# A change to a kernel

A Trainium2 kernel in raw Bass. Each change is traced through the code before it is run; then its result is given, and at the end why.

## The inputs

From the reference program:

~~~python
D_MODEL = 2048
BATCH = 1
SEQ = 512
DEPTH = 1
DEC_BATCH = 8
DEC_SEQ = 4
PAST_LEN = 2048
PAGE_SIZE = 128
MIX_WIDTH = D_MODEL
MLA_WIDTH = MIX_WIDTH // 2
CMLP_WIDTH = MIX_WIDTH - MLA_WIDTH
V_HEAD = 128
MLA_HEADS = MLA_WIDTH // V_HEAD
QK_NOPE = 128
QK_ROPE = 64
Q_RANK = 512
KV_RANK = 256
CHUNK = 128
CMLP_GW = 128
CMLP_GROUPS = CMLP_WIDTH // CMLP_GW
D_IN = Q_RANK + KV_RANK + QK_ROPE + 2 * CMLP_WIDTH
MEM_LEN = 256
MEM_HEADS = 4
MEM_HD = 128
MEM_INNER = MEM_HEADS * MEM_HD
D_FF = 4 * D_MODEL
Q_BLOCK = 128
ROPE_THETA = 10000.0
EPS = 1e-6
MLA_SCALE = (QK_NOPE + QK_ROPE) ** -0.5
kernel_name = 'hymba_mla_chunkmlp_decoder_step'
~~~

The reference program's inputs, by name, type and shape:

~~~text
x_prompt: float32 [1, 512, 2048]
x_sample: float32 [8, 4, 2048]
cache_kv_latent: float32 [1, 160, 128, 256]
cache_k_rope: float32 [1, 160, 128, 64]
cache_mem_k: float32 [1, 8, 256, 4, 128]
cache_mem_v: float32 [1, 8, 256, 4, 128]
page_table: int32 [8, 16]
mem_prompt: float32 [1, 256, 2048]
norm_mix_g: float32 [1, 2048]
w_in: float32 [1, 2048, 2880]
q_norm_g: float32 [1, 512]
w_q_up: float32 [1, 512, 1536]
kv_norm_g: float32 [1, 256]
w_uk: float32 [1, 256, 8, 128]
w_uv: float32 [1, 256, 8, 128]
v_norm_g: float32 [1, 1024]
w_spatial: float32 [1, 8, 128, 128]
b_spatial: float32 [1, 8, 128]
attn_out_g: float32 [1, 1024]
cmlp_out_g: float32 [1, 1024]
w_out: float32 [1, 2048, 2048]
norm_mem_g: float32 [1, 2048]
mem_in_g: float32 [1, 2048]
w_mem_q: float32 [1, 2048, 512]
w_mem_k: float32 [1, 2048, 512]
w_mem_v: float32 [1, 2048, 512]
w_mem_o: float32 [1, 512, 2048]
norm_ffn_g: float32 [1, 2048]
w_ffn_up: float32 [1, 2048, 8192]
w_ffn_down: float32 [1, 8192, 2048]
final_norm_g: float32 [2048]
~~~

## The kernel

This version passes the check below. Parts that the changes do not touch are left out, as marked.

~~~python
from contextlib import ExitStack
import concourse.bass as bass
from concourse import mybir
F32 = mybir.dt.float32
F32R = mybir.dt.float32r
I32 = mybir.dt.int32
ALU = mybir.AluOpType
ACT = mybir.ActivationFunctionType
AX = mybir.AxisListType.X
P = 128
D = 2048
KD = D // P
NP, NB, TS = 512, 8, 4
NS = NB * TS
TOK = NP + NS
HALF = TOK // 2
HEADS, ROPE, RT = 8, 64, 2
# ... lines 18 to 22 left out
UP_PAIRS, UP_UNITS, UP_TERMS = 32, 128, 7
DOWN_PAIRS, DOWN_OUTS, DOWN_UNITS = 32, 8, 128
FULL, SEVEN = 2, 30
EPS = 1e-6
MLA_SCALE = float((128 + ROPE) ** -0.5)
# ... lines 28 to 31 left out
U_QUP, U_KV, U_OUT, U_MEMQ, U_MEMO, U_FFN = 62, 68, 72, 104, 112, 120
U_SEVEN, U_DOWN = U_FFN + 4 * FULL, U_FFN + UP_UNITS
UNITS = U_FFN + UP_UNITS + DOWN_UNITS
DOWN_ROUNDS = DOWN_PAIRS + DOWN_OUTS - 1
ROUND_PAIRS = [range(max(0, r - DOWN_OUTS + 1), min(DOWN_PAIRS - 1, r) + 1) for r in range(DOWN_ROUNDS)]
ITEMS = [(r, p) for r in range(DOWN_ROUNDS) for p in ROUND_PAIRS[r]]
ROUND_OUT = [r % DOWN_OUTS for r in range(DOWN_ROUNDS)]
# ... lines 39 to 54 stand in the diff
STAT_NO = {s: i for i, s in enumerate(STATS)}
SQ0, ADD0 = {}, {}
_sq = _ad = 0
for _s in STATS:
# ... lines 59 to 61 left out
GAINS = {}
_g = 0
for _s, _n in (("x", 16), ("q", 4), ("kv", 2), ("v", 8), ("a", 8), ("c", 8), ("x2", 16), ("m", 16), ("x3", 16),
               ("x4", 16)):
# ... lines 66 to 68 left out
C_ID, C_ONE, C_COS, C_SIN = 0, 128, 256, 256 + TOK
# ... lines 70 to 76 left out
class Chain:
    def __init__(self, eng, sem):
        self.eng, self.sem, self.n, self.loop = eng, sem, 0, None
# ... lines 80 to 83 left out
    def enter(self, i, per):
        self.base, self.per, self.n0 = self.n, per, self.n
        self.loop, self.n = i * per + self.base, 0
    def leave(self, trips):
# ... lines 88 to 94 stand in the diff
        at_end = [ARENA]
        def place(name, shape, dt, at):
            size = 4
            for s in shape[1:]:
                size *= s
            assert at % 32 == 0 and at + size <= 229344, (name, at, size)
            return nc.alloc_sbuf_tensor_at(name, shape, dt, offset=at)
# ... lines 102 to 108 left out
        def sem(name):
            return ctx.enter_context(nc.semaphore(name))
        RAW = fixed("raw", [P, 4, 8, 128])
        HL = [fixed(f"hl{s}", [P, 2, 8, 128], F32R) for s in range(2)]
        C = fixed("consts_sb", [P, N_CONST])
        G = fixed("gains_sb", [P, N_GAINS])
        ACCA = place("head_square_sum", [P, TOK], F32, ARENA + 13312)
        S_AT = at_end[0]
        RX = fixed("rstd_x", [P, TOK])
        TMP_AT = at_end[0]
        TMP = [fixed(f"square{s}", [P, TOK]) for s in range(2)]
        ACC_AT = at_end[0]
        ACC = fixed("square_sum", [P, TOK])
# ... lines 122 to 134 left out
        HM, HN, HS, HR = HM2[:, 0:4], HN2[:, 0:4], HS2[:, 0:4], HR2[:, 0:4]
# ... lines 136 to 152 left out
        EPSC = fixed("eps", [P, 1])
        WARM = fixed("table_loads", [P, len(STATS) + 1])
        PTAB = fixed("page_ids", [1, NB * PAGES], I32)
        TB = at_end[0]
        T = TOK * 4
        XG = place("xg", [P, 2, KD, TOK], F32R, TB)
        Z = place("z", [P, Z_TILES, TOK], F32, TB + 32 * T)
        X = place("x", [P, KD, TOK], F32, TB + 32 * T)
# ... lines 161 to 173 left out
        Q = place("q_heads", [P, 12, TOK], F32, TB + 60 * T)
        KK = place("k_heads", [P, HEADS, NP], F32, TB + 63552)
        VV = place("v_heads", [P, 4, 1024], F32, TB + 79936)
# ... lines 177 to 217 left out
        def x_raw(i, side, part):
            t0, t1 = ((0, 4), (1, 6))[side]
            if i == 5:
                return [(x_term(5, t0, part), slice(0, HALF)), (x_term(5, t1, part), slice(HALF, TOK))]
# ... lines 222 to 232 left out
        UW = place("up_units", [P, 6, 8, 128], F32, ARENA)
        HLU = [place("hl_sums", [P, 2, 8, 128], F32R, TB + 38 * T), HL[1]]
        HLA = [place(f"hl_blocks{s}", [P, 2, 6, 128], F32R, TB + 32 * T + 6144 * s) for s in range(2)]
        HO = place("hidden_out", [P, 2, TOK], F32, TMP_AT)
# ... lines 237 to 247 stand in the diff
            return HB[i][:, {0: 0, 6: 1, 1: 2}[term], part, :]
        CST = [place("down_out0", [P, 2, TOK], F32, TB + 46 * T),
# ... lines 250 to 257 stand in the diff
        PMK = [place("mem_probs_spread", [P, MH, SPREAD], F32, S_AT + 4608), QMK]
        MS = place("mem_sample_probs", [P, MEM], F32, TB + 133632)
        MOR = place("mem_sample_rows", [P, 128], F32, QAS_AT + 512)
        PSUM = ctx.enter_context(nc.psum_tensor("psum", [P, 8, 512], F32))
        ident, ones = C[:, C_ID:C_ID + 128], C[:, C_ONE:C_ONE + 128]
# ... lines 263 to 270 left out
        ld_w = [sem(f"loaded_unit_slot{s}") for s in range(4)]
        ld_kt = [sem(f"loaded_page_cols{q}") for q in range(4)]
        ld_nat = sem("loaded_page_rows")
        w_hi, w_lo, w_used = sem("unit_hi"), sem("unit_lo"), sem("unit_used")
# ... lines 275 to 277 left out
        sq, added, stat_sum, root, rstd = [sem(n) for n in "squared added squares_summed rooted rstd_ready".split()]
# ... lines 279 to 312 left out
        u_s1, u_s2, u_sum, u_hi, u_lo, u_sum_lo = [
            sem(n) for n in ("up_first_sum up_second_sums up_sums up_blocks_hi up_blocks_lo up_sums_lo").split()]
        u_term, u_copied, u_ev, u_relu, h_sq = [
            sem(n) for n in "up_terms_done up_terms_copied up_evacuated up_relu hidden_squared".split()]
# ... lines 317 to 334 stand in the diff
            def load_unit(n, s, after):
                sp.wait_ge(w_lo, after)
                sp.dma_start(RAW[:, s, :, :], w_stream[bass.ds(n, 1), :, :, :].rearrange("a p b n -> (a p) b n"))\
                    .then_inc(ld_w[s], 16)
            def load_units(first, n):
                with sp.Fori(0, n // 4) as i:
                    for s in range(4):
                        load_unit(i * 4 + (first + s), s, i * 4 + (first + s + 1))
# ... lines 343 to 345 left out
            sp.wait_ge(ld_pg, 16)
            sp.wait_ge(w_used, U_QUP + 1)
# ... lines 348 to 352 left out
            for b in range(NB):
                sp.wait_ge(kt_used, b + 1)
                for q in range(4):
                    if b == 0 and q == 2:
                        sp.wait_ge(w_lo, U_OUT + 2 + 4)
# ... lines 358 to 362 left out
            sp.wait_ge(kt_used, NB + 1)
            load_unit(U_OUT + 2, 2, U_OUT + 3)
            sp.wait_ge(s_cols, NB)
            sp.wait_ge(stat_sum, STAT_NO["a"] + 1)
            load_unit(U_OUT + 3, 3, U_OUT + 4)
            load_units(U_OUT + 4, U_MEMO + 4 - U_OUT - 4)
            sp.wait_ge(w_used, U_MEMO)
            sp.dma_start(CK[:, :, :, :], mem_k_t).then_inc(ld_ck, 16)
            sp.dma_start(CV[:, :, :, :], mem_v_p).then_inc(ld_cv, 16)
# ... lines 372 to 374 left out
            sp.wait_ge(t_out, G_MEMO + KD)
            sp.dma_start(x_keep, X[:, :, :]).then_inc(st_x, 16)
            for n in (U_FFN + 6, U_FFN + 7):
                load_unit(n, n % 4, n + 1)
            def load_up(j, u):
                sp.wait_ge(u_lo, j * 4 + (u + 1))
                sp.dma_start(UW[:, u, :, :], w_stream[bass.ds(j * 4 + (U_SEVEN + u), 1), :, :, :]
                             .rearrange("a p b n -> (a p) b n")).then_inc(ld_u[u], 16)
# ... lines 383 to 445 stand in the diff
            sp.wait_ge(st_y, 16 * KD // 2)
        @block.gpsimd
        def _(pool):
            pool.sem_inc(w_lo, 4)
            def unit_low(i, s):
                pool.wait_ge(w_hi, i * 4 + (s + 1))
                nc.gpsimd.tensor_tensor(HL[s % 2][:, 1, :, :], RAW[:, s, :, :], HL[s % 2][:, 0, :, :].bitcast(F32),
                                        ALU.subtract).then_inc(w_lo, 1)
# ... lines 454 to 459 left out
            pool.wait_ge(w_used, U_KV)
            with pool.Fori(0, NB) as b:
                _, rows_of = nc.values_load_multi_w_load_instructions(
                    PTAB[0:1, bass.ds(b * PAGES, PAGES)], engines=[mybir.EngineType.Pool], min_val=0,
                    max_val=pool_n.shape[0] - 1)
                pool.wait_ge(pvs, b + 1)
                for g in range(PAGES):
                    pool.dma_start(NAT[:, g, :], pool_n[bass.ds(rows_of[g], 1), :, :]
# ... lines 468 to 470 left out
            with pool.Fori(U_OUT // 4 + 1, U_SEVEN // 4) as i:
                for s in range(4):
                    unit_low(i, s)
            pool.wait_ge(st_x, 16)
            for r in range(DOWN_ROUNDS):
                if r in DIRECT:
# ... lines 477 to 484 stand in the diff
            act.dma_start(G[:, :], gains).then_inc(ld_g, 16)
            for c in range(4):
                act.dma_start(X[:, 4 * c:4 * c + 4, :], x_t[:, 4 * c:4 * c + 4, :]).then_inc(ld_x[c], 16)
            act.dma_start(C[:, :], consts).then_inc(ld_c, 16)
            act.dma_start(MR[:, :, :], mem_t).then_inc(ld_m, 16)
            act.dma_start(PTAB[:, :], pages).then_inc(ld_pg, 16)
# ... lines 491 to 493 left out
            def hi(n):
                act.wait_ge(ld_w[n % 4], 16 * (n // 4 + 1))
                if n >= 2:
                    act.wait_ge(w_used, n - 1)
                nc.scalar.copy(HL[n % 2][:, 0, :, :], RAW[:, n % 4, :, :]).then_inc(w_hi, 1)
            def hi_loop(i, k, first, per=4):
                n = first + k
                act.wait_ge(ld_w[n % 4], (i * (per // 4) + (n // 4 + 1)) * 16)
                act.wait_ge(w_used, i * per + (n - 1))
                nc.scalar.copy(HL[n % 2][:, 0, :, :], RAW[:, n % 4, :, :]).then_inc(w_hi, 1)
            def square(name, k, src, w=TOK):
                if k == 0:
                    no = STAT_NO[name]
                    if no:
                        act.wait_ge(stat_sum, no)
                    nc.scalar.activation(ACC[:, 0:w], src, ACT.Square).then_inc(sq, 1)
# ... lines 510 to 514 left out
                nc.scalar.activation(TMP[k % 2][:, 0:w], src, ACT.Square).then_inc(sq, 1)
            def sqrt(name, dst, bank, width, w, free):
                no = STAT_NO[name]
                nc.scalar.activation(WARM[:, no:no + 1], EPSC[:, :], ACT.Sqrt)
                act.wait_ge(stat_sum, STAT_NO[name] + 1)
                for s, v in free:
                    act.wait_ge(s, v)
                if w == TOK:
                    src = PSUM[:, bank:bank + 2, 0:HALF]
                    out = dst[:, :].rearrange("p (a n) -> p a n", a=2)
                else:
                    src, out = PSUM[:, bank, 0:w], dst[:, 0:w]
                nc.scalar.activation(out, src, ACT.Sqrt, bias=EPSC[:, 0:1], scale=1.0 / width).then_inc(root, 1)
# ... lines 528 to 530 left out
            for k in range(KD):
                act.wait_ge(ld_x[k // 4], 16)
                nc.scalar.activation(XG[:, 0, k, :], X[:, k, :], ACT.Copy, scale=G[:, k:k + 1]).then_inc(xg_hi, 1)
# ... lines 534 to 557 left out
            def squares(name, first, n, at):
                for k in range(first, first + n):
                    act.wait_ge(t_out, at + k + 1)
# ... lines 561 to 638 left out
            def head_exp(h):
                act.wait_ge(nb, h + 1)
                for qb in range(4):
                    n = (qb + 1) * 128
                    last = nc.scalar.activation(PR[:, P_AT[qb]:P_AT[qb] + n], PSUM[:, qb, 0:n], ACT.Exp,
                                                bias=HN[:, qb:qb + 1], scale=MLA_SCALE,
# ... lines 645 to 709 left out
            def split_hi(name, first):
                for k in range(KD):
                    act.wait_ge(w_used, first)
                    act.wait_ge(t_out, {"x2": G_MEMQ, "x3": G_FFN}[name])
                    nc.scalar.activation(XG[:, 0, k, :], X[:, k, :], ACT.Copy,
                                         scale=G[:, GAINS[name] + k:GAINS[name] + k + 1]).then_inc(xg_hi, 1)
# ... lines 716 to 748 left out
            no = len(STATS)
# ... lines 750 to 769 left out
            def x3_square(k):
# ... lines 771 to 773 left out
                dst = TMP[k % 2] if k else ACC
                nc.scalar.activation(dst[:, :], X[:, k, :], ACT.Square).then_inc(x3_sq, 1)
            def two(t):
                return t.rearrange("p (a n) -> p a n", a=2)
            def x_blocks_hi(k):
                act.wait_ge(t_out, G_MEMO + k + 1)
                if k >= 12:
                    act.wait_ge(w_used, U_FFN)
                g = G[:, GAINS["x3"] + k:GAINS["x3"] + k + 1]
                for dst, cols in x_raw(k // 2, k % 2, 0):
                    src = X[:, k, cols]
                    last = nc.scalar.activation(dst, two(src) if len(dst.shape) == 3 else src, ACT.Copy, scale=g)
                last.then_inc(x_hi, 1)
            def scaled_block(i):
                k = 2 * i
                return nc.scalar.activation(EV[2 + i % 2][:, :], X[:, k, HALF:TOK], ACT.Copy,
                                            scale=G[:, GAINS["x3"] + k:GAINS["x3"] + k + 1])
# ... lines 791 to 805 left out
            def x_last_hi(i):
                act.wait_ge(z_sum, i + 1)
                nc.scalar.copy(x_term(i, 4, 0), x_last_raw(i)).then_inc(z_hi, 1)
            def up_blocks_hi(j, r):
                act.wait_ge(ld_u[r % 4], (j + (r // 4 + 1)) * 16)
                act.wait_ge(w_used, j * 4 + (U_SEVEN + r - 1))
                nc.scalar.copy(HLA[r % 2][:, 0, :, :], UW[:, r % 4, 2:8, :]).then_inc(u_hi, 1)
            def up_sums_hi(j, r):
                s = r % 2
                act.wait_ge(u_sum, j * 4 + (r + 1))
                nc.scalar.copy(HLU[s][:, 0, :, :], UW[:, 4 + s, :, :]).then_inc(w_hi, 1)
            def hidden_square(j):
                act.wait_ge(u_relu, j * 2 + 2)
                nc.scalar.activation(HO[:, :, :], HO[:, :, :], ACT.Square).then_inc(h_sq, 1)
# ... lines 820 to 831 left out
            for v in range(8):
# ... lines 833 to 841 left out
                if v == 1:
                    sqrt("x3", RX, 0, D, TOK, [(t_out, G_MEMQ + 4)])
                if v == 4:
                    hidden_square(0)
                if v > 4:
                    act.wait_ge(w_used, U_FFN + v)
# ... lines 848 to 851 left out
            act.wait_ge(st_x, 16)
            up_blocks_hi(0, 0)
            up_sums_hi(0, 0)
            def up_copy(j, n):
                bank, dst, free = ((0, 0, 5), (2, 2, 7), (3, 3, 6), (4, 4, 7))[n]
# ... lines 857 to 877 stand in the diff
                if first:
                    act.wait_ge(w_used, U_SEVEN)
                    x_block_again(6)
                    x_block_again(7)
                    x_last_hi(6)
                    x_last_hi(7)
# ... lines 884 to 895 stand in the diff
                    form_hi(-1)
                for n in range(4):
                    up_copy(j, n)
            up_pair(0, True, False)
            with act.Fori(1, SEVEN - 1) as j:
                up_pair(j, False, False)
            up_pair(SEVEN - 1, False, True)
            def down_copies(r):
# ... lines 904 to 916 stand in the diff
                if q < DOWN_UNITS - 1:
                    up_blocks_hi(0, n + 1)
                for r in MID_ENDS:
                    if ROUND_END[r] // 2 == q:
                        down_copies(r)
                if q < DOWN_UNITS - 1:
                    up_sums_hi(0, n + 1)
                if q == 1:
                    hidden_square(UP_PAIRS - 1)
                form_hi(q)
                for r in range(DOWN_ROUNDS):
# ... lines 928 to 937 stand in the diff
            step = Chain(dve, vch)
            tt, ts, stt = nc.vector.tensor_tensor, nc.vector.tensor_scalar, nc.vector.scalar_tensor_tensor
            nc.vector.memset(EPSC[:, :], EPS).then_inc(eps_ok, 1)
# ... lines 941 to 943 left out
            dve.sem_inc(pt_lo, 1)
            dve.sem_inc(u_lo, 4)
            dve.sem_inc(u_ev, 7)
            dve.sem_inc(st_h, 16)
            dve.sem_inc(ol, 1)
            dve.sem_inc(h_out, 1)
            dve.wait_ge(ld_g, 16)
            def accumulate(name, w=TOK):
                for k in range(1, SQUARED[name]):
# ... lines 953 to 955 left out
                    tt(ACC[:, 0:w], ACC[:, 0:w], TMP[k % 2][:, 0:w], ALU.add).then_inc(added, 1)
            def split_lo(name, base):
                for k in range(KD):
                    dve.wait_ge(xg_hi, base + k + 1)
                    g = GAINS[name] + k
                    stt(XG[:, 1, k, :], X[:, k, :], G[:, g:g + 1], XG[:, 0, k, :].bitcast(F32), ALU.mult,
                        ALU.subtract).then_inc(xg_lo, 1)
            def invert(name, dst, w=TOK):
                dve.wait_ge(root, STAT_NO[name] + 1)
                nc.vector.reciprocal(dst[:, 0:w], dst[:, 0:w]).then_inc(rstd, 1)
                dve.wait_ge(rstd, STAT_NO[name] + 1)
# ... lines 967 to 971 left out
            def z_out(g):
                dve.wait_ge(w_used, 2 * (g + 1))
                tt(two(Z[:, g, :]), banks(g), two(RX[:, :]), ALU.mult).then_inc(t_out, 1)
# ... lines 975 to 997 left out
            def normed(name, k, at, done):
                g = GAINS[name] + k
                stt(Z[:, at + k, :], Z[:, at + k, :], G[:, g:g + 1], RB[:, :], ALU.mult, ALU.mult).then_inc(done, 1)
# ... lines 1001 to 1134 left out
            for h in range(HEADS):
                src = Q[ROPE * (h % 2):ROPE * (h % 2) + ROPE, 8 + h // 2, NP:TOK].rearrange("p (b t) -> p b t", b=NB)
# ... lines 1137 to 1153 left out
            def stage_v(h, link):
                src = VV[:, :, bass.ds(h * 128, 128)]
# ... lines 1156 to 1393 left out
            def x_blocks_lo(k):
                dve.wait_ge(x_hi, k + 1)
                g = G[:, GAINS["x3"] + k:GAINS["x3"] + k + 1]
                for (lo, cols), (hi_part, _) in zip(x_raw(k // 2, k % 2, 1), x_raw(k // 2, k % 2, 0)):
                    src = X[:, k, cols]
# ... lines 1399 to 1405 left out
            def x_sums_made(i):
# ... lines 1407 to 1412 left out
                stt(s2, b0, gb, s5, ALU.mult, ALU.subtract).then_inc(x_sum, 1)
# ... lines 1414 to 1418 left out
            def x_last_made(i):
                ga, gb, a0, a1, b0, b1 = scaled_parts(i)
                dve.wait_ge(z_ready, i + 1)
                dve.wait_ge(w_used, U_FFN + 5 + i // 2)
                stt(x_last_raw(i), b1, gb, a1, ALU.mult, ALU.subtract).then_inc(z_sum, 1)
            def x_last_lo(i):
                dve.wait_ge(z_hi, i + 1)
                tt(x_term(i, 4, 1), x_last_raw(i), x_term(i, 4, 0).bitcast(F32), ALU.subtract).then_inc(z_lo, 1)
            def full_pair_out(j):
                dve.wait_ge(w_used, U_FFN + 4 * j + 4)
                dve.wait_ge(st_h, 16 * j + 16)
# ... lines 1430 to 1433 left out
            def up_sums(j, r):
                s, at = r % 2, r % 4
                w, d = UW[:, at, :, :], UW[:, 4 + s, :, :]
                dve.wait_ge(ld_u[at], (j + (r // 4 + 1)) * 16)
                if r >= 2:
                    dve.wait_ge(u_sum_lo, j * 4 + (r - 1))
                tt(d[:, 0:2, :], w[:, 0:2, :], w[:, 6:8, :], ALU.add).then_inc(u_s1, 1)
# ... lines 1441 to 1446 left out
                tt(d[:, 6:8, :], w[:, 4:6, :], d[:, 4:6, :], ALU.subtract).then_inc(u_sum, 1)
# ... lines 1448 to 1451 left out
            def up_sums_lo(j, r):
                s = r % 2
                dve.wait_ge(w_hi, j * 4 + (U_SEVEN + r + 1))
                tt(HLU[s][:, 1, :, :], UW[:, 4 + s, :, :], HLU[s][:, 0, :, :].bitcast(F32), ALU.subtract)\
                    .then_inc(u_sum_lo, 1)
# ... lines 1457 to 1460 left out
            def up_first_out(j):
                dve.wait_ge(st_h, j * 16 + (16 * FULL + 16))
                dve.wait_ge(u_copied, j * 4 + 1)
                dve.wait_ge(u_term, j * 6 + 2)
                tt(c11, term(1), e0, ALU.add).then_inc(u_ev, 1)
            def up_middle_out(j):
                dve.wait_ge(u_ev, j * 7 + 8)
                dve.wait_ge(u_term, j * 6 + 6)
                dve.wait_ge(u_copied, j * 4 + 4)
                tt(e0, term(5), e0, ALU.add).then_inc(u_ev, 1)
                dve.wait_ge(u_ev, j * 7 + 9)
                tt(e4, e0, e4, ALU.subtract).then_inc(u_ev, 1)
                dve.wait_ge(u_ev, j * 7 + 10)
                tt(e0, e0, e3, ALU.subtract).then_inc(u_ev, 1)
            def up_last_out(j):
                dve.wait_ge(u_ev, j * 7 + 11)
                dve.wait_ge(w_used, j * 4 + (U_SEVEN + 4))
                tt(c12, term(6), e0, ALU.add).then_inc(u_ev, 1)
                tt(c22, e4, e3, ALU.subtract).then_inc(u_ev, 1)
                tt(c21, e4, e2, ALU.add).then_inc(u_ev, 1)
            def up_relu(j):
# ... lines 1482 to 1505 stand in the diff
                dve.wait_ge(h_hi, 2 * p + 2)
                tt(HA[i][:, :, 1, :], HAR[i][:, :, 1, :], HA[i][:, :, 0, :].bitcast(F32), ALU.subtract)\
# ... lines 1508 to 1522 stand in the diff
                else:
                    full_pair_out(1)
                up_blocks_lo(j, 1)
                if not first:
                    up_last_out(j - 1)
                up_sums_lo(j, 1)
                if not first:
                    up_relu(j - 1)
# ... lines 1531 to 1533 left out
                    for i in (6, 7):
                        x_last_lo(i)
                for r in (2, 3, 4):
# ... lines 1537 to 1546 stand in the diff
                if i > 1:
                    for k in (2 * i - 4, 2 * i - 3):
                        if k < 12:
# ... lines 1550 to 1557 left out
            dve.sem_inc(sum_ok, 1)
            for k in range(12, 16):
                x_blocks_lo(k)
            for v in range(8):
# ... lines 1562 to 1569 left out
                if v == 1:
                    invert("x3", RX)
                if v > 4:
                    for i in (2 * v - 10, 2 * v - 9):
# ... lines 1574 to 1579 stand in the diff
            up_blocks_lo(0, 0)
            up_sums_lo(0, 0)
            up_sums(0, 1)
            up_pair(0, True, False)
            with dve.Fori(1, SEVEN - 1) as j:
# ... lines 1585 to 1594 stand in the diff
                tt(out_tiles(r)[0], term(1), e0, ALU.add).then_inc(u_ev, 1)
            def down_last_out(r):
                j, o = SEVEN + r, ROUND_OUT[r]
                _, d12, d21, d22 = out_tiles(r)
                dve.wait_ge(u_ev, 7 * j + 11)
                if r in MID_ENDS:
                    dve.wait_ge(half_used, HALVES + MID_ENDS.index(r) + 1)
                else:
                    dve.wait_ge(w_used, U_DOWN + ROUND_END[r] // 2 + 1)
                tt(d12, term(6), e0, ALU.add).then_inc(u_ev, 1)
                tt(d22, e4, e3, ALU.subtract).then_inc(u_ev, 1)
                tt(d21, e4, e2, ALU.add).then_inc(u_ev, 1)
                if r in DIRECT:
                    dve.wait_ge(u_ev, 7 * j + 14)
                    dve.wait_ge(*x_out_loaded(o))
                    tt(XO[o][:, :, :], XO[o][:, :, :], CST[r % 2][:, :, :], ALU.add).then_inc(o_sum, 1)
            def out_add(k):
# ... lines 1612 to 1618 stand in the diff
                inside = [r for r in MID_ENDS if ROUND_END[r] == 2 * q]
                after = [r for r in range(DOWN_ROUNDS) if ROUND_END[r] == 2 * q + 1]
                if q == 0:
# ... lines 1622 to 1636 stand in the diff
                if not before and q < DOWN_UNITS - 2:
                    up_sums(0, n + 2)
                if q < DOWN_UNITS - 1:
# ... lines 1640 to 1644 left out
                if q < DOWN_UNITS - 1:
                    up_sums_lo(0, n + 1)
                for r in inside:
                    up_middle_out(SEVEN + r)
                    down_last_out(r)
# ... lines 1650 to 1666 stand in the diff
                    g = GAINS["x4"] + 2 * o + d
                    stt(XO[o][:, d, :], XO[o][:, d, :], G[:, g:g + 1], RX[:, :], ALU.mult, ALU.mult).then_inc(y_ok, 1)
        @block.tensor
        def _(pe):
            mm = nc.tensor.matmul
            pe.sem_inc(kt_used, 1)
            pe.sem_inc(pvs, 1)
            def tile_block(g, slot, blk, src, k, start, stop):
                s = first_bank(g)
                for n, (wp, xp) in enumerate(PASSES):
                    for half in range(2):
                        last = mm(PSUM[:, s + half, 0:HALF], HL[slot][:, wp, blk, :],
                                  src[:, xp, k, HALF * half:HALF * (half + 1)],
                                  start=start and n == 0, stop=stop and n == 2)
                return last
            def wide_tile(g, n, i=None, per=0, tiles=0, ready=None):
# ... lines 1683 to 1686 left out
                for half in range(2):
                    pe.wait_ge(w_lo, n + half + 5 if i is None else i * per + (n + half + 5))
# ... lines 1689 to 1693 left out
                    last.then_inc(w_used, 1)
            def sum_squares(name, bank, w=TOK, acc=ACC):
                pe.wait_ge(sq, SQ0[name] + SQUARED[name])
                if name in ("a", "x2", "x3", "x4"):
                    pe.wait_ge(sum_ok, ("a", "x2", "x3", "x4").index(name) + 1)
# ... lines 1699 to 1706 left out
                last.then_inc(stat_sum, 1)
# ... lines 1708 to 1713 left out
            pe.wait_ge(root, 1)
# ... lines 1715 to 1727 left out
            def mem_k(h):
                g = G_MEMK + h
                pe.wait_ge(t_out, g - 1)
                for half in range(2):
# ... lines 1732 to 1740 left out
                    last.then_inc(w_used, 1)
# ... lines 1742 to 2035 left out
            def up_unit(j, u, first):
                s = u % 2
                for term in range(UP_TERMS):
# ... lines 2039 to 2042 left out
                    if u == 0:
# ... lines 2044 to 2046 left out
                        elif term in (0, 2, 3, 4):
                            pe.wait_ge(u_copied, j * 4 + (-3, 0, -2, -1, 0)[term])
# ... lines 2049 to 2060 left out
                last.then_inc(w_used, 1)
            for j in range(FULL):
                for u in range(4):
                    n = U_FFN + 4 * j + u
                    pe.wait_ge(w_lo, n + 5)
                    if j and u == 0:
                        pe.wait_ge(root, STAT_NO["x3"] + 1)
# ... lines 2068 to 2079 left out
                    last.then_inc(w_used, 1)
# ... lines 2081 to 2087 left out
            def down_term(q, item, term, at):
                r, p = ITEMS[item]
                s, b, pairs, j = q % 2, item % 2, ROUND_PAIRS[r], SEVEN + r
                if p == pairs[0]:
                    if term in (0, 2, 3, 4):
                        pe.wait_ge(u_copied, at(32, 4 * j + {0: -3, 2: -2, 3: -1, 4: 0}[term]))
                    else:
                        pe.wait_ge(u_ev, at(56, 7 * j + {1: 1, 5: 2, 6: 5}[term]))
                if p == r and term in (0, 2):
                    pe.wait_ge(h_lo, at(16, 2 * p + (1 if term == 0 else 2)))
# ... lines 2098 to 2107 left out
            def unit_ready(q, term, at):
                if term == 0:
                    pe.wait_ge(u_lo, at(32, 4 * SEVEN + q + 5))
                if term == 3:
                    pe.wait_ge(u_sum_lo, at(32, 4 * SEVEN + q + 1))
            def down_unit(q, at):
                if ITEMS[2 * q][0] == ITEMS[2 * q + 1][0]:
                    for term in range(UP_TERMS):
                        unit_ready(q, term, at)
                        for item in (2 * q, 2 * q + 1):
                            last = down_term(q, item, term, at)
                else:
                    for item in (2 * q, 2 * q + 1):
                        for term in range(UP_TERMS):
                            if item % 2 == 0:
                                unit_ready(q, term, at)
                            last = down_term(q, item, term, at)
                last.then_inc(w_used, 1)
            first = ITEMS.index((STEADY, 0)) // 2
            for q in range(first):
                down_unit(q, lambda k, v: v)
            with pe.Fori(0, 3) as i:
                for q in range(first, first + 32):
# ... lines 2131 to 2141 stand in the diff
           norm_mix_g, w_in, q_norm_g, w_q_up, kv_norm_g, w_uk, w_uv, v_norm_g, w_spatial, b_spatial, attn_out_g,
           cmlp_out_g, w_out, norm_mem_g, mem_in_g, w_mem_q, w_mem_k, w_mem_v, w_mem_o, norm_ffn_g, w_ffn_up,
           w_ffn_down, final_norm_g):
    import numpy as np
# ... lines 2146 to 2192 left out
    half = ROPE // 2
# ... lines 2194 to 2214 left out
    ins = {
# ... lines 2216 to 2228 left out
        "pages": a(page_table).astype(np.int32).reshape(1, -1),
        "mem_k_t": a(cache_mem_k)[0].transpose(3, 0, 2, 1),
        "mem_v_p": a(cache_mem_v)[0].reshape(NB, MB, P, MH * P).transpose(2, 0, 1, 3),
    }
    nc = bacc.Bacc("TRN2", target_bir_lowering=False, num_devices=1)
    arrays, args = {}, []
    for name, v in ins.items():
        v = np.ascontiguousarray(v)
        arrays[f"in_{name}"] = v
        args.append(nc.dram_tensor(f"in_{name}", v.shape, mybir.dt.from_np(v.dtype), kind="ExternalInput").ap())
    for i, shape in enumerate(_OUTS):
# ... lines 2240 to 2245 stand in the diff
    def rows(t):
        return np.ascontiguousarray(t.transpose(2, 1, 0)).reshape(t.shape[2], -1)
    y, kv, pe = rows(y), rows(kv), np.ascontiguousarray(pe.T)
    return (y[None, :NP], y[NP:].reshape(NB, TS, D),
# ... lines 2250 to 2254 left out
~~~

## The check

Each version is built for the chip and then run in the instruction-level simulator with its race detector on. The run must end, and the outputs must be finite and agree with the reference within bounds. A version can fail by a data race, a semaphore race, a deadlock, NaN or inf, wrong values, a read of memory that it has not written, or a refusal by the build. The simulator fills memory that was never written with NaN and refuses most reads of bytes that still belong to an earlier tile.

## Change 1, to the kernel above

~~~diff
--- before.py
+++ after.py
@@ -39,16 +39,18 @@
 ROUND_END = {r: ITEMS.index((r, ROUND_PAIRS[r][-1])) for r in range(DOWN_ROUNDS)}
 MID_ENDS = [r for r in range(DOWN_ROUNDS) if ROUND_END[r] % 2 == 0]
 STEADY = DOWN_OUTS - 1
-FORM_AT = {p: (-3, -2, -1, 1, 3, 6, 9, 12)[p] if p < 8 else 14 + 4 * (p - 8) + 1 for p in range(DOWN_PAIRS)}
+FREED = {p: p // 2 - 4 if p < 8 else ITEMS.index((p - 1, p - 8)) // 2 for p in range(DOWN_PAIRS)}
+LO_AT = {p: (-1, 0, 0, 2, 5, 8, 11, 15)[p] if p < 8 else FREED[p] + 5 for p in range(DOWN_PAIRS)}
+HI_AT = {p: max(LO_AT[p] - 1, -1) for p in range(DOWN_PAIRS)}
+LOAD_AT = {p: (2, 2, 3, 3, 5, 6, 7, 8)[p] if p < 8 else FREED[p] + 6 for p in range(DOWN_PAIRS)}
+LAST = DOWN_ROUNDS - DOWN_OUTS
 DIRECT = (DOWN_ROUNDS - 2, DOWN_ROUNDS - 1)
-OUT_ORDER = (7, 0, 1, 5, 6, 2, 3, 4)
+OUT_ORDER = (5, 6)
 UNIT_LOADS = 16 * (U_SEVEN // 4)
 HALVES, X3_SQUARED, X3_ADDED, X3_SUMS, PAGE_ROWS = 14, 16, 15, 8, 16 * NB * PAGES
-OUT_AT = [121, 123, 126]
+OUT_AT = [118, 121, 124, 126]
 def form_after(p):
-    if p < 8:
-        return U_SEVEN + 4 * SEVEN - 4 + p // 2 + 1
-    return U_DOWN + ITEMS.index((p - 1, p - 8)) // 2 + 1
+    return U_DOWN + FREED[p] + 1
 G_IN, G_MEMK, G_MEMV, G_QUP, G_KV, G_OUT, G_MEMQ, G_MEMO, G_FFN = 0, 23, 27, 28, 40, 56, 72, 76, 92
 STATS = ("x", "m", "q", "kv", "v", "c", "a", "x2", "x3", "x4")
 SQUARED = {"x": 16, "m": 16, "q": 4, "kv": 2, "v": 8, "c": 8, "a": 0, "x2": 0, "x3": 0, "x4": 0}
@@ -88,7 +90,7 @@
         assert self.n == self.per, (self.n, self.per)
         self.loop, self.n = None, self.base + trips * self.per
 def trunk(nc, w_stream, x_t, mem_t, gains, consts, w_sp_t, w_sp_4, b_sp, w_uk_t, w_uv_p, pool_t, pool_n,
-          pages, mem_k_t, mem_v_p, y_t, kv_t, pe_t, mk_t, mv_p, cv_t, x_keep, h_keep):
+          pages, mem_k_t, mem_v_p, y_t, kv_t, pe_t, mk_t, mv_p, cv_t, x_keep, h_keep, h_sums):
     with ExitStack() as ctx:
         ctx.enter_context(nc.sbuf_tensor("arena", [P, 53200], F32))
         ARENA = 16512
@@ -237,11 +239,12 @@
         EV = [place(f"half_sum{i}", [P, HALF], F32, at)
               for i, at in enumerate([QAS_AT + 4 * HALF * n for n in range(4)] + [ACC_AT])]
         assert QAS_AT + 16 * HALF <= EV_END
-        HIN = [place(f"hidden_in{b}", [P, 4, HALF], F32, TB + (42 + 2 * b) * T) for b in range(2)]
+        HSB = place("hidden_sums_out", [P, 4, HALF], F32, TB + 42 * T)
         SLOT_AT = ((14, 18), (21, 25), (48, 52), (55, 59), (62, 66), (28, 69), (0, 4), (7, 11))
         HA = [place(f"hidden_sums{i}", [P, 4, 2, HALF], F32R, TB + at[0] * T) for i, at in enumerate(SLOT_AT)]
         HAR = [place(f"hidden_sums_raw{i}", [P, 4, 2, HALF], F32, TB + at[0] * T) for i, at in enumerate(SLOT_AT)]
         HB = [place(f"hidden_terms{i}", [P, 3, 2, HALF], F32R, TB + at[1] * T) for i, at in enumerate(SLOT_AT)]
+        HBR = [place(f"hidden_terms_raw{i}", [P, 3, 2, HALF], F32, TB + at[1] * T) for i, at in enumerate(SLOT_AT)]
         def h_term(i, term, part):
             if term in (2, 3, 4, 5):
                 return HA[i][:, term - 2, part, :]
@@ -250,8 +253,9 @@
                place("down_out1", [P, 2, TOK], F32, ARENA + 32768 + 4 * C_COS)]
         assert 4 * C_COS + 8 * TOK <= 4 * N_CONST
         XO = [place(f"x_out{o}", [P, 2, TOK], F32, TB + at * T) for o, at in enumerate((16, 18, 21, 23, 25, 48, 50, 14))]
-        SQO = [place(f"out_squares{b}", [P, 2, TOK], F32, TB + (42 + 2 * b) * T) for b in range(2)]
-        ACO = place("out_square_sum", [P, 2, TOK], F32, TB + 52 * T)
+        SQO = place("out_squares", [P, 2, TOK], F32, TB + 42 * T)
+        ACO = place("out_square_sum", [P, 2, TOK], F32, TB + 44 * T)
+        SQX = {o: place(f"out_squares{o}", [P, 2, TOK], F32, TB + at * T) for o, at in ((3, 55), (4, 57), (5, 59), (6, 62))}
         TERM_BANK = (4, 5, 6, 0, 1, 2, 3)
         SPREAD = (NS + TS) * NB
         QMK = place("mem_q_spread", [P, MH, SPREAD], F32, S_AT)
@@ -317,18 +321,19 @@
         h_hi, h_lo = sem("hidden_hi"), sem("hidden_lo")
         h_step, h_sum = sem("hidden_sum_steps"), sem("hidden_sums_made")
         o_sq, o_add, o_sum = x3_sq, x3_add, x_sum
-        ld_hin, ld_xo = ld_w[0:2], ld_w[2:4]
+        ld_hin, ld_xo = ld_w, ld_w[2:4]
         ld_u = [sem(f"loaded_up_slot{s}") for s in range(4)]
-        st_x, st_h = sem("stored_x_kept"), sem("stored_hidden")
+        st_x, st_h, st_s = sem("stored_x_kept"), sem("stored_hidden"), sem("stored_hidden_sums")
         ks_ok, half_used, sum_ok = sem("sample_latents_kept"), sem("unit_half_used"), sem("residual_squares_summed")
         y_ok = sem("y_ready")
         st_out, st_y, st_mk = sem("stored_small"), sem("stored_y"), sem("stored_mem_kv")
         st_acc = (ld_nat, sem("stored_down_out"))
         def acc_stored(r):
             return st_acc[r % 2], (PAGE_ROWS, 0)[r % 2] + 16 * (r // 2 + 1)
+        def hidden_loaded(p):
+            return ld_hin[p % 4], UNIT_LOADS + 32 * (p // 4 + 1)
         def x_out_loaded(o):
-            k = OUT_ORDER.index(o)
-            return ld_xo[k % 2], UNIT_LOADS + 16 * (k // 2 + 1)
+            return ld_xo[OUT_ORDER.index(o)], UNIT_LOADS + 32 * (DOWN_PAIRS // 4) + 16
         block = ctx.enter_context(nc.Block())
         @block.sync
         def _(sp):
@@ -383,63 +388,59 @@
             def store_hidden(j):
                 sp.wait_ge(h_sq, j + 1)
                 sp.dma_start(h_keep[:, bass.ds(j * 2, 2), :], HO[:, :, :]).then_inc(st_h, 16)
+            def store_sums(j):
+                sp.wait_ge(h_sum, j + 1)
+                sp.dma_start(h_sums[:, bass.ds(j * 4, 4), :], HSB[:, :, :]).then_inc(st_s, 16)
             for u in range(4):
                 sp.wait_ge(w_lo, U_SEVEN + u + 1)
                 load_up(0, u)
                 if u == 1:
                     store_hidden(0)
+            store_sums(0)
             for u in range(4):
                 load_up(1, u)
                 if u == 1:
                     store_hidden(1)
+                    store_sums(1)
             with sp.Fori(0, SEVEN - 2) as j:
                 load_up(j + 2, 0)
                 load_up(j + 2, 1)
                 store_hidden(j + FULL)
+                store_sums(j + FULL)
                 load_up(j + 2, 2)
                 load_up(j + 2, 3)
             def load_up_unit(q):
                 sp.wait_ge(u_lo, 4 * SEVEN + q + 1)
                 sp.dma_start(UW[:, q % 4, :, :], w_stream[U_DOWN + q]).then_inc(ld_u[q % 4], 16)
             def load_hidden(p):
-                if p >= 2:
-                    sp.wait_ge(h_lo, 2 * p - 2)
+                i = p % 8
+                if p >= 4:
+                    sp.wait_ge(h_lo, 2 * (p - 4) + 2)
                 sp.wait_ge(st_h, 16 * (p + 2))
-                sp.dma_start(HIN[p % 2][:, :, :], h_keep[:, 2 * p:2 * p + 2, :].rearrange("p d (h n) -> p (d h) n", h=2))\
-                    .then_inc(ld_hin[p % 2], 16)
+                sp.wait_ge(st_s, 16 * (p + 1))
+                sp.wait_ge(w_used, form_after(p))
+                sp.dma_start(HBR[i][:, :, 1, :],
+                             h_keep[:, 2 * p:2 * p + 2, :].rearrange("p d (h n) -> p (d h) n", h=2)[:, 1:4, :])\
+                    .then_inc(ld_hin[p % 4], 16)
+                sp.dma_start(HAR[i][:, :, 1, :], h_sums[:, 4 * p:4 * p + 4, :]).then_inc(ld_hin[p % 4], 16)
             def load_x_out(o, r):
-                k = OUT_ORDER.index(o)
                 sp.wait_ge(*acc_stored(r))
-                if k >= 2:
-                    sp.wait_ge(*x_out_loaded(OUT_ORDER[k - 2]))
-                sp.dma_start(XO[o][:, :, :], x_keep[:, 2 * o:2 * o + 2, :]).then_inc(ld_xo[k % 2], 16)
-            load_hidden(0)
-            load_hidden(1)
-            load_up_unit(0)
-            load_up_unit(1)
-            store_hidden(UP_PAIRS - 2)
-            load_up_unit(2)
-            load_hidden(2)
-            load_up_unit(3)
-            load_hidden(3)
-            for q in range(4, DOWN_UNITS):
+                sp.dma_start(XO[o][:, :, :], x_keep[:, 2 * o:2 * o + 2, :]).then_inc(ld_xo[OUT_ORDER.index(o)], 16)
+            for q in range(DOWN_UNITS):
                 load_up_unit(q)
-                if q == 5:
+                if q == 1:
+                    store_hidden(UP_PAIRS - 2)
+                    store_sums(UP_PAIRS - 2)
+                if q == 8:
                     store_hidden(UP_PAIRS - 1)
-                for p in range(4, DOWN_PAIRS):
-                    if q == FORM_AT[p - 2] + 5:
+                if q == 10:
+                    store_sums(UP_PAIRS - 1)
+                for p in range(DOWN_PAIRS):
+                    if q == LOAD_AT[p]:
                         load_hidden(p)
-                if q == 121:
-                    load_x_out(7, DOWN_ROUNDS - DOWN_OUTS)
-                if q == 123:
-                    load_x_out(0, DOWN_ROUNDS - DOWN_OUTS + 1)
-                if q == 126:
-                    load_x_out(1, DOWN_ROUNDS - DOWN_OUTS + 2)
             sp.wait_ge(w_used, U_DOWN + (ITEMS.index((33, 26)) // 2 + 1))
             for o, r in ((5, DIRECT[0]), (6, DIRECT[1])):
                 load_x_out(o, r - DOWN_OUTS)
-            for o in (2, 3, 4):
-                load_x_out(o, DOWN_ROUNDS - DOWN_OUTS + 1 + o)
             for n, o in enumerate((7, 0, 1, 2, 3, 4, 5, 6)):
                 sp.wait_ge(y_ok, 2 * n + 2)
                 sp.dma_start(y_t[:, 2 * o:2 * o + 2, :], XO[o][:, :, :]).then_inc(st_y, 16)
@@ -477,8 +478,15 @@
                     continue
                 o = ROUND_OUT[r]
                 pool.wait_ge(u_ev, 7 * (SEVEN + r) + 14)
-                pool.dma_start(x_keep[:, 2 * o:2 * o + 2, :], CST[r % 2][:, :, :], accum_op=ALU.add)\
-                    .then_inc(st_acc[r % 2], 16)
+                if r < LAST:
+                    pool.dma_start(x_keep[:, 2 * o:2 * o + 2, :], CST[r % 2][:, :, :], accum_op=ALU.add)\
+                        .then_inc(st_acc[r % 2], 16)
+                else:
+                    pool.wait_ge(*acc_stored(r - DOWN_OUTS))
+                    if r >= LAST + 2:
+                        pool.wait_ge(o_sq, X3_SQUARED + r - LAST - 1)
+                    pool.dma_start(XO[o][:, :, :], x_keep[:, 2 * o:2 * o + 2, :], accum_op=ALU.add)\
+                        .then_inc(st_acc[r % 2], 16)
         @block.scalar
         def _(act):
             act.sem_inc(pst, 1)
@@ -857,21 +865,15 @@
                 act.wait_ge(u_term, j * 6 + (bank + 1))
                 act.wait_ge(u_ev, j * 7 + free)
                 nc.scalar.copy(EV[dst][:, :], PSUM[:, TERM_BANK[bank], 0:HALF]).then_inc(u_copied, 1)
-            def hidden_terms_hi(p):
+            def hidden_hi(p):
                 i = p % 8
-                act.wait_ge(ld_hin[p % 2], UNIT_LOADS + 16 * (p // 2 + 1))
-                act.wait_ge(w_used, form_after(p))
-                nc.scalar.copy(HB[i][:, :, 0, :], HIN[p % 2][:, 1:4, :]).then_inc(h_hi, 1)
-            def hidden_sums_hi(p):
-                i = p % 8
-                act.wait_ge(h_sum, p + 1)
+                act.wait_ge(*hidden_loaded(p))
+                nc.scalar.copy(HB[i][:, :, 0, :], HBR[i][:, :, 1, :]).then_inc(h_hi, 1)
                 nc.scalar.copy(HA[i][:, :, 0, :], HAR[i][:, :, 1, :]).then_inc(h_hi, 1)
             def form_hi(q):
                 for p in range(DOWN_PAIRS):
-                    if FORM_AT[p] + 1 == q:
-                        hidden_sums_hi(p)
-                    if FORM_AT[p] == q:
-                        hidden_terms_hi(p)
+                    if HI_AT[p] == q:
+                        hidden_hi(p)
             def up_pair(j, first, final):
                 up_blocks_hi(j, 1)
                 up_sums_hi(j, 1)
@@ -884,12 +886,8 @@
                 up_blocks_hi(j, 2)
                 up_sums_hi(j, 2)
                 hidden_square(j + 1)
-                if final:
-                    form_hi(-3)
                 up_blocks_hi(j, 3)
                 up_sums_hi(j, 3)
-                if final:
-                    form_hi(-2)
                 up_blocks_hi(j, 4)
                 up_sums_hi(j, 4)
                 if final:
@@ -904,13 +902,13 @@
                 for n in range(4):
                     up_copy(SEVEN + r, n)
             def out_square(k, o):
-                if k >= 3:
-                    act.wait_ge(o_add, X3_ADDED + k - 2)
+                if k in (2, 3):
+                    act.wait_ge(o_add, X3_ADDED + k - 1)
                 if o in (5, 6):
                     act.wait_ge(o_sum, X3_SUMS + o - 4)
                 else:
-                    act.wait_ge(*x_out_loaded(o))
-                dst = SQO[k % 2] if k else ACO
+                    act.wait_ge(*acc_stored(LAST + (o + 1) % DOWN_OUTS))
+                dst = ACO if k == 0 else SQO if k < 4 else SQX[o]
                 nc.scalar.activation(dst[:, :, :], XO[o][:, :, :], ACT.Square).then_inc(o_sq, 1)
             for q in range(DOWN_UNITS):
                 n = 4 * SEVEN + q
@@ -928,10 +926,14 @@
                     if ROUND_END[r] == 2 * q + 1:
                         down_copies(r)
                 if q in OUT_AT:
-                    out_square(OUT_AT.index(q), (7, 0, 1)[OUT_AT.index(q)])
-            for k, o in enumerate((2, 3, 4, 5, 6)):
-                out_square(3 + k, o)
-            sqrt("x4", RX, 6, D, TOK, [])
+                    out_square(OUT_AT.index(q), (7, 0, 1, 2)[OUT_AT.index(q)])
+            for k, o in enumerate((3, 5, 4, 6)):
+                out_square(4 + k, o)
+            no = STAT_NO["x4"]
+            nc.scalar.activation(WARM[:, no:no + 1], EPSC[:, :], ACT.Sqrt)
+            act.wait_ge(stat_sum, no + 1)
+            nc.scalar.activation(RX[:, :].rearrange("p (a n) -> p a n", a=2), PSUM[:, 4:8:3, 0:HALF], ACT.Sqrt,
+                                 bias=EPSC[:, 0:1], scale=1.0 / D).then_inc(root, 1)
             act.wait_ge(st_out, 48)
         @block.vector
         def _(dve):
@@ -1482,24 +1484,21 @@
                 dve.wait_ge(u_ev, j * 7 + 14)
                 for d in range(2):
                     stt(HO[:, d, :], HO[:, d, :], 0.0, RX[:, :], ALU.max, ALU.mult).then_inc(u_relu, 1)
-            def hidden_differences(p):
-                i, src = p % 8, HIN[p % 2]
-                dve.wait_ge(ld_hin[p % 2], UNIT_LOADS + 16 * (p // 2 + 1))
-                dve.wait_ge(w_used, form_after(p))
-                tt(HAR[i][:, 1:3, 1, :], src[:, 1:3, :], src[:, 0:1, :].to_broadcast([P, 2, HALF]), ALU.subtract)\
+            def hidden_sums(p, first=False):
+                src = HO[:, :, :].rearrange("p d (h n) -> p (d h) n", h=2)
+                dve.wait_ge(h_sq, p + 1)
+                if not first:
+                    dve.wait_ge(st_s, p * 16)
+                tt(HSB[:, 1:3, :], src[:, 1:3, :], src[:, 0:1, :].to_broadcast([P, 2, HALF]), ALU.subtract)\
                     .then_inc(h_step, 1)
-            def hidden_fifth(p):
-                i = p % 8
-                dve.wait_ge(h_step, 2 * p + 1)
-                tt(HAR[i][:, 3, 1, :], HIN[p % 2][:, 2, :], HAR[i][:, 1, 1, :], ALU.add).then_inc(h_step, 1)
-            def hidden_second(p):
-                i = p % 8
-                dve.wait_ge(h_step, 2 * p + 2)
-                tt(HAR[i][:, 0, 1, :], HIN[p % 2][:, 3, :], HAR[i][:, 3, 1, :], ALU.subtract).then_inc(h_sum, 1)
+                dve.wait_ge(h_step, p * 2 + 1)
+                tt(HSB[:, 3, :], src[:, 2, :], HSB[:, 1, :], ALU.add).then_inc(h_step, 1)
+                dve.wait_ge(h_step, p * 2 + 2)
+                tt(HSB[:, 0, :], src[:, 3, :], HSB[:, 3, :], ALU.subtract).then_inc(h_sum, 1)
             def hidden_terms_lo(p):
                 i = p % 8
                 dve.wait_ge(h_hi, 2 * p + 1)
-                tt(HB[i][:, :, 1, :], HIN[p % 2][:, 1:4, :], HB[i][:, :, 0, :].bitcast(F32), ALU.subtract)\
+                tt(HB[i][:, :, 1, :], HBR[i][:, :, 1, :], HB[i][:, :, 0, :].bitcast(F32), ALU.subtract)\
                     .then_inc(h_lo, 1)
             def hidden_sums_lo(p):
                 i = p % 8
@@ -1508,15 +1507,9 @@
                     .then_inc(h_lo, 1)
             def form_lo(q):
                 for p in range(DOWN_PAIRS):
-                    if FORM_AT[p] + 1 == q:
+                    if LO_AT[p] == q:
                         hidden_terms_lo(p)
                         hidden_sums_lo(p)
-            def form_sums(q):
-                for p in range(DOWN_PAIRS):
-                    if FORM_AT[p] == q:
-                        hidden_differences(p)
-                        hidden_fifth(p)
-                        hidden_second(p)
             def up_pair(j, first, final):
                 if not first:
                     up_middle_out(j - 1)
@@ -1537,10 +1530,11 @@
                     up_sums(j, r)
                     up_blocks_lo(j, r)
                     up_sums_lo(j, r)
-                    if final:
-                        form_lo(r - 5)
-                        form_sums(r - 5)
+                    if r == 3:
+                        hidden_sums(j + 1)
                 up_first_out(j)
+                if final:
+                    form_lo(-1)
                 up_sums(j, 5)
             for i in range(8):
                 residual(2 * i)
@@ -1574,6 +1568,7 @@
                         x_last_made(i)
                     for i in (2 * v - 10, 2 * v - 9):
                         x_last_lo(i)
+            hidden_sums(0, True)
             dve.wait_ge(st_x, 16)
             dve.wait_ge(w_used, U_SEVEN - 1)
             up_sums(0, 0)
@@ -1585,10 +1580,13 @@
                 up_pair(j, False, False)
             up_pair(SEVEN - 1, False, True)
             def out_tiles(r):
-                return [CST[r % 2][:, d, HALF * h:HALF * h + HALF] for d in range(2) for h in (1, 0)]
+                t = CST[r % 2] if r < LAST or r in DIRECT else XO[ROUND_OUT[r]]
+                return [t[:, d, HALF * h:HALF * h + HALF] for d in range(2) for h in (1, 0)]
             def down_first_out(r):
                 j = SEVEN + r
-                if r >= 2:
+                if r in DIRECT:
+                    dve.wait_ge(*acc_stored(r - DOWN_OUTS))
+                elif 2 <= r < LAST:
                     dve.wait_ge(*acc_stored(r - 2))
                 dve.wait_ge(u_copied, 4 * j + 1)
                 dve.wait_ge(u_term, 6 * j + 2)
@@ -1612,7 +1610,7 @@
                 dve.wait_ge(o_sq, X3_SQUARED + k + 1)
                 if k > 1:
                     dve.wait_ge(o_add, X3_ADDED + k - 1)
-                tt(ACO[:, :, :], ACO[:, :, :], SQO[k % 2][:, :, :], ALU.add).then_inc(o_add, 1)
+                tt(ACO[:, :, :], ACO[:, :, :], SQO[:, :, :], ALU.add).then_inc(o_add, 1)
             for q in range(DOWN_UNITS):
                 n = 4 * SEVEN + q
                 before = [r for r in range(DOWN_ROUNDS) if ROUND_END[r] == 2 * q - 1]
@@ -1622,15 +1620,14 @@
                     up_middle_out(SEVEN - 1)
                     up_blocks_lo(0, n + 1)
                     up_last_out(SEVEN - 1)
-                    up_sums_lo(0, n + 1)
-                    up_relu(SEVEN - 1)
                     for r in inside:
                         down_first_out(r)
                         up_middle_out(SEVEN + r)
                         down_last_out(r)
+                    up_sums_lo(0, n + 1)
+                    form_lo(q)
+                    up_relu(SEVEN - 1)
                     up_sums(0, n + 2)
-                    form_lo(q)
-                    form_sums(q)
                     continue
                 for r in before:
                     up_middle_out(SEVEN + r)
@@ -1650,17 +1647,14 @@
                 if before and q < DOWN_UNITS - 2:
                     up_sums(0, n + 2)
                 form_lo(q)
-                form_sums(q)
+                if q == 4:
+                    hidden_sums(UP_PAIRS - 1)
                 if q - 1 in OUT_AT[1:]:
                     out_add(OUT_AT.index(q - 1))
                 for r in after:
                     down_first_out(r)
             up_middle_out(SEVEN + DOWN_ROUNDS - 1)
             down_last_out(DOWN_ROUNDS - 1)
-            for k in range(3, 8):
-                out_add(k)
-            dve.wait_ge(o_add, X3_ADDED + 7)
-            dve.sem_inc(sum_ok, 1)
             invert("x4", RX)
             for o in (7, 0, 1, 2, 3, 4, 5, 6):
                 for d in range(2):
@@ -2131,11 +2125,15 @@
                     down_unit(q, lambda k, v: i * k + v)
             for q in range(first + 96, DOWN_UNITS):
                 down_unit(q, lambda k, v: v)
-            pe.wait_ge(sum_ok, 4)
-            for half in range(2):
-                for d in range(2):
-                    last = mm(PSUM[:, 6 + half, 0:HALF], ones, ACO[:, d, HALF * half:HALF * half + HALF], start=d == 0,
-                              stop=d == 1)
+            pe.wait_ge(u_copied, 4 * (SEVEN + DOWN_ROUNDS - 1) + 1)
+            pe.wait_ge(o_add, X3_ADDED + 3)
+            for n, t in enumerate((ACO, SQX[3], SQX[5], SQX[4], SQX[6])):
+                if n:
+                    pe.wait_ge(o_sq, X3_SQUARED + 4 + n)
+                for half, bank in enumerate((4, 7)):
+                    for d in range(2):
+                        last = mm(PSUM[:, bank, 0:HALF], ones, t[:, d, HALF * half:HALF * half + HALF],
+                                  start=n == 0 and d == 0, stop=n == 4 and d == 1)
             last.then_inc(stat_sum, 1)
 _OUTS = [[P, KD, TOK], [P, RT, TOK], [ROPE, TOK], [P, MH, MEM], [P, MB, 512], [P, 8, NS]]
 def kernel(x_prompt, x_sample, cache_kv_latent, cache_k_rope, cache_mem_k, cache_mem_v, page_table, mem_prompt,
@@ -2240,6 +2238,7 @@
         args.append(nc.dram_tensor(f"out_{i}", shape, F32, kind="ExternalOutput").ap())
     args.append(nc.dram_tensor("x_keep", [P, KD, TOK], F32, kind="Internal").ap())
     args.append(nc.dram_tensor("h_keep", [P, 2 * UP_PAIRS, TOK], F32, kind="Internal").ap())
+    args.append(nc.dram_tensor("h_sums", [P, 4 * UP_PAIRS, HALF], F32, kind="Internal").ap())
     trunk(nc, *args)
     res = run_bass_kernel_spmd(nc, [arrays], core_ids=[0]).results[0]
     y, kv, pe, mk, mv, cv = (np.asarray(res[f"out_{i}"]) for i in range(len(_OUTS)))
~~~

### Trace

1. Hunks in order.
- Constants: `FREED`, `LO_AT`, `HI_AT`, `LOAD_AT`, `LAST` (31), a two-entry `OUT_ORDER`, `OUT_AT`, `form_after`.
- `trunk` gains the DRAM tensor `h_sums`.
- `HIN` goes. `HSB` is at TB+42T, and `HBR` aliases `HB` as F32.
- `SQO` becomes one buffer at 42T, `ACO` is at 44T, and `SQX` lies in old slots.
- Semaphores: `ld_hin` is all four `ld_w`; `st_s` is new; `hidden_loaded` and `x_out_loaded` are recounted.
- SP: `store_sums`, a new `load_hidden`, shorter x_out loads.
- Pool: rounds from 31 accumulate `x_keep` into `XO`.
- ACT: `hidden_hi`, `out_square`, and a final sqrt from banks 4 and 7.
- DVE: `hidden_sums` replaces three functions, `out_tiles` may be `XO`, and the waits of `down_first_out` change.
- PE: the closing sum runs over `ACO` and four `SQX`.

2. Tables. Round r starts at item r(r+1)/2 up to r = 7 (28), then 8 per round up to 31 (220), then 228, 235, 241, 246, 250, 253, 255. `FREED[8]` = 28//2 = 14 and `FREED[31]` = 212//2 = 106. Pair p-8 is last used in round p-1, whose first item it is, so `form_after(p)` = U_DOWN + FREED + 1 follows that use. For p < 8 it gives 248 + p//2 - 3; the old form gave 128 + 120 - 4 + p//2 + 1, the same number. Closed.

3. Counts on `ld_w`. `UNIT_LOADS` = 16·32 = 512. Pair p adds 32 on `ld_w[p % 4]`. Pair 0 waits 544, pair 4 waits 576. `load_hidden(4)` first waits `h_lo` 2, which follows ACT's wait for pair 0, so two pairs do not share a semaphore in flight. After pair 30, `ld_w[2]` is 768, and `x_out_loaded(5)` is 512 + 256 + 16 = 784. The SP wait on item (33,26) follows PE's first use of pairs 30 and 31. Closed.

4. Does the new SP order deadlock? `store_sums(1)` sits before `load_up(1, 2)` and needs `h_sum` 2. DVE gives it in `up_pair(0)` at r = 3, after loads (0,0) to (0,3) and `hidden_square(1)`, all available by then. `hidden_sums(1)` waits `st_s` 16, given by `store_sums(0)`. In the loop, `store_sums(j + FULL)` follows the same pattern up to pair 29. Pair 30 is stored at q = 1, and pair 31 is formed at q = 4 and stored at q = 10. `load_hidden(31)` waits `st_s` 512 = 32·16. No cycle appears in the printed lines.

5. Who else owns the bytes of `HSB`? T = 544·4 = 2176. `HSB` takes 4·272·4 = 4352 bytes = 2T, so 42T to 44T. `HLU[0]` is 8192 bytes from 38T, ending at 41.76T. `HLA` ends at about 37.65T. `X = place("x", [P, KD, TOK], F32, TB + 32 * T)` spans 32T to 48T, so tile k is at 32T + kT. `HSB` is therefore exactly `X[:, 10]` and `X[:, 11]`. The removed `HIN` used these bytes only at the end of the up phase and in the down phase; `HSB` is written much earlier.

6. First write of `HSB`. DVE now issues `hidden_sums(0, True)` and only afterwards `dve.wait_ge(st_x, 16)`. The call waits `h_sq` 1 and, being first, no `st_s`. It then writes `HSB[:, 1:3, :]`, followed by `HSB[:, 3, :]` and `HSB[:, 0, :]`.

7. Compute readers of `X[10]` and `X[11]`. `x_last_made(5)` reads `X[11]` at v = 7, earlier in DVE's own stream. ACT's `scaled_block(5)` fills an `EV` half used in that block's sums; its wait is in left-out lines. X tiles 12 to 15, read again by `x_block_again(6)` and `(7)` and by `x_last_made(6)` and `(7)`, are at 44T to 48T and outside `HSB`. No fault from these.

8. DMA reader of `X[10]` and `X[11]`. SP issues `sp.dma_start(x_keep, X[:, :, :]).then_inc(st_x, 16)` after `t_out` reaches G_MEMO + KD. That DMA reads all of X, and its own increment is on `st_x`. Does the `h_sq` wait imply it? `hidden_square(0)` runs at ACT's v = 4, and ACT's `act.wait_ge(st_x, 16)` comes after the whole v loop. Pool's `pool.wait_ge(st_x, 16)` comes after its `Fori` over the units up to U_SEVEN. Neither orders the store before `h_sq` 1.

9. Could a later unit load carry the order? `x_last_made(5)` waits `w_used` U_FFN + 7, which needs unit U_FFN + 6, loaded by SP after the `x_keep` DMA on the same queue. The Trainium skill's DMA page says completion is not FIFO per issuing engine, and that only the full increment of a DMA's own semaphore shows it is done. A landed unit load therefore says nothing about the `x_keep` store. DVE's v loop has left-out lines (1562 to 1569), but a wait for `st_x` there would leave the printed one after the loop with no work. On the printed lines, DVE writes `X[10]` and `X[11]` while the store may still be reading them. Nothing orders the two: a data race on SBUF.

10. Down-phase accumulation. `down_first_out` waits `acc_stored(r - 2)` only for 2 <= r < 31, and otherwise `acc_stored(r - 8)` for 37 and 38. Pool's round 31 waits `acc_stored(23)`, so its DMA can be in flight with round 29's on the same `st_acc[1]`. SP's later `load_x_out(5, 29)` waits for round 29's value, which round 31's increments could help to meet. The skill warns of this for two DMAs sharing a semaphore. Round 33 is held by `o_sq` 17, after ACT's wait for round 31; round 31 has no such hold. This is a second, later suspicion, a semaphore race.

11. Slots in the tail. `XO[7]` (14T to 16T) lies in slot 0, whose pair 24 is last used at item 220, well before round 31 ends at 227. `XO[2]` to `XO[4]` lie in slot 1 (pair 25, last round 32) and are written from round 34 on. `SQX[3]`, `[4]` and `[5]` lie in slot 3 (pair 27, last round 34), and `SQX[6]` in slot 4 (pair 28, last round 35). The squares come later. `SQO` shares 42T with `HSB`, and ACT has by then waited for `hidden_loaded(31)`, which follows `st_s` 512. Closed.

12. Closing sum. Banks 4 and 7 lie three apart, as `4:8:3` picks. PE waits `u_copied` for round 38's first copy, which evacuates bank 4, and `o_add` 18 covers `ACO`. Each `SQX` waits its own `o_sq`: 21, 22, 23, 24. Start and stop are set per bank. The removed `sum_ok` increment goes with its removed wait. Closed.

13. Weighing. The earliest fault is the `HSB` write over `X[10]` and `X[11]` before `st_x`, which no printed wait orders. The shared count on `st_acc[1]` comes only near the end. Values would probably be right by timing, but a detector that follows ordering should report the overwrite first. The doubt is how it treats DMAs on one queue. The forecast is a data race.

Verdict before the run: it fails with a data race (chance of passing: 14 in 100).

### Result

The version passed the check. It also gave the right result on a Trainium2 chip.

## Why change 1 passed

A near version failed with a semaphore race:

~~~text
SemaphoreRace: Pool (I-3119) increments semaphore 123:loaded_page_rows from 2336 to 2352 and is not ordered after Activation (I-5596)'s wait for it >= 2336, which can be met by Pool (I-3113) (incremented it to 2336) and also by this update: on hardware the wait may pass after either.
~~~

From that version to this one:

~~~diff
--- before.py
+++ after.py
@@ -484,4 +484,6 @@
                 else:
                     pool.wait_ge(*acc_stored(r - DOWN_OUTS))
+                    if r >= LAST + 2:
+                        pool.wait_ge(o_sq, X3_SQUARED + r - LAST - 1)
                     pool.dma_start(XO[o][:, :, :], x_keep[:, 2 * o:2 * o + 2, :], accum_op=ALU.add)\
                         .then_inc(st_acc[r % 2], 16)
~~~

The riskiest places are the new `XO` accumulations, whose DMAs share `st_acc`, and the early write of `HSB`.

`acc_stored(34)` is 2048 + 16·18 = 2336. `out_square(3, 2)` waits for it, since `LAST + (2 + 1) % 8` = 34. Round 36 raises the same semaphore to 2352. In the near version only `acc_stored(28)` and `u_ev` held that DMA, so the message pairs its increment (Pool I-3119) with Activation's wait (I-5596). The rule behind the message: an increment that can also meet a wait must be ordered after that wait or after the increments that the wait counted. `pool.wait_ge(o_sq, X3_SQUARED + r - LAST - 1)` asks for 20 at r = 36, the fourth square's own increment, which follows the wait. Rounds 33, 34 and 35 ask for 17, 18 and 19, for the squares of rounds 31, 32 and 33.

`HSB` overwrites `X[:, 10]` and `X[:, 11]`, which the `x_keep` store only reads. `x_last_made(5)` waits `w_used` U_FFN + 7, hence for unit U_FFN + 6, loaded after that store on the same queue. The Trainium skill's DMA page says a completed later descriptor shows that an earlier one has finished reading. Both DMAs have 128 partitions outermost, so by that page both use all 16 engines. That the checker credits this path is likely; no message shows it.

The trace in hindsight. Step 9 went wrong. It took "completion is not FIFO" to mean that a landed unit load says nothing about the store. The same skill page separates the halves: in one queue of one engine, completion of a later descriptor guarantees that earlier ones have finished reading, not writing. The hazard was a write over the store's source, so finished reading was enough. Step 9 had already quoted the chain `w_used` U_FFN + 7.

Step 10's suspicion also closes. ACT's `out_square(0, 7)` at q = 118 waits `st_acc[1]` for 256, which needs rounds 29 and 31 both. SP's `load_up_unit(127)` waits `u_lo` 248, hence the low blocks of down unit 123 after the initial 4; these are split after ACT's high copy, which follows that square. So SP reaches its wait for 240 after both DMAs have finished. DVE's wait in round 37 follows `out_add(1)`. The step worked out the `o_sq` hold for round 33 but not the pairs it protects in rounds 34 to 36. The passing version has neither alleged fault.

To carry over. When a buffer is placed over the source of an earlier DMA, ask whether a later DMA on the same queue and engines is known complete, since that proves the earlier reads done. When DMAs share a counted semaphore, hold each increment behind the waits for the previous value or behind the increments that those waits count, unless the waiting engine already knows both DMAs finished.
